# Start-up of the kernel: order of the activation and weight loads, and loading and transposing the gain columns in two parts

A Trainium2 kernel in raw Bass, reviewed for correctness before it was run.

## The reference

~~~python
import jax, jax.numpy as jnp
from jax import lax
import numpy as np
D_MODEL = 2048
BATCH = 1
SEQ = 256
DEPTH = 1
GRID_W = 64
WIN_R = 8
WIN_C = 16
ATTN_HEADS = 8
HEAD_DIM = 128
D_ATTN = ATTN_HEADS * HEAD_DIM
D_CONV = D_MODEL // 2
CONV_WIDTH = 31
CONV_PAD = CONV_WIDTH // 2
D_FF = -(-8 * D_MODEL // (3 * 256)) * 256
EPS = 1e-6
IN_SPLITS = [D_ATTN, D_ATTN, D_ATTN, D_CONV, D_CONV, D_MODEL, D_MODEL]
N_IN = sum(IN_SPLITS)
def rms_norm(x, g):
    xf = x.astype(jnp.float32)
    y = xf * lax.rsqrt(jnp.mean(xf * xf, axis=-1, keepdims=True) + EPS) * g.astype(jnp.float32)
    return y.astype(x.dtype)
def layer_norm(x, g, b):
    xf = x.astype(jnp.float32)
    mu = jnp.mean(xf, axis=-1, keepdims=True)
    xc = xf - mu
    var = jnp.mean(xc * xc, axis=-1, keepdims=True)
    y = xc * lax.rsqrt(var + EPS) * g.astype(jnp.float32) + b.astype(jnp.float32)
    return y.astype(x.dtype)
def neighbourhood_attention(q, k, v, rpb):
    B, S, H, Dh = q.shape
    rows = S // GRID_W
    kr = min(WIN_R, rows)
    kc = min(WIN_C, GRID_W)
    qg = q.reshape(B, rows, GRID_W, H, Dh)
    kg = k.reshape(B, rows, GRID_W, H, Dh)
    vg = v.reshape(B, rows, GRID_W, H, Dh)
    col = jnp.arange(GRID_W)
    col_start = jnp.clip(col - kc // 2, 0, GRID_W - kc)
    col_idx = col_start[:, None] + jnp.arange(kc)[None, :]
    dc = col_idx - col[:, None]
    rpb_cols = rpb[:, :, dc + WIN_C - 1]
    scale = HEAD_DIM ** -0.5
    def one_row(r):
        r_start = jnp.clip(r - kr // 2, 0, rows - kr)
        kb = lax.dynamic_slice_in_dim(kg, r_start, kr, axis=1)
        vb = lax.dynamic_slice_in_dim(vg, r_start, kr, axis=1)
        kw = kb[:, :, col_idx]
        vw = vb[:, :, col_idx]
        qr = lax.dynamic_index_in_dim(qg, r, axis=1, keepdims=False)
        s = jnp.einsum('bwhd,biwjhd->bhwij', qr, kw).astype(jnp.float32) * scale
        dr = r_start + jnp.arange(kr) - r
        bias = jnp.transpose(rpb_cols[:, dr + WIN_R - 1], (0, 2, 1, 3))
        s = s + bias[None].astype(jnp.float32)
        p = jax.nn.softmax(s.reshape(B, H, GRID_W, kr * kc), axis=-1)
        p = p.reshape(B, H, GRID_W, kr, kc).astype(vw.dtype)
        return jnp.einsum('bhwij,biwjhd->bwhd', p, vw)
    out = lax.map(one_row, jnp.arange(rows))
    return jnp.transpose(out, (1, 0, 2, 3, 4)).reshape(B, S, H * Dh)
def conformer_conv(a, b, w_dw, b_dw, ln_g, ln_b, w_pw):
    z = a * jax.nn.sigmoid(b)
    z = lax.conv_general_dilated(
        z, w_dw[:, None, :].astype(z.dtype), window_strides=(1,),
        padding=[(CONV_PAD, CONV_PAD)],
        dimension_numbers=('NWC', 'WIO', 'NWC'),
        feature_group_count=z.shape[-1]) + b_dw
    z = layer_norm(z, ln_g, ln_b)
    z = jax.nn.silu(z)
    return z @ w_pw
def first_inputs(seed: int = 0) -> dict:
    key = jax.random.key(seed)
    ks = jax.random.split(key, 20)
    f32 = jnp.float32
    nrm = lambda k, shape, s: jax.random.normal(k, shape, f32) * s
    gain = lambda k, n: 1.0 + 0.05 * jax.random.normal(k, (DEPTH, n), f32)
    return {
        'x': jax.random.normal(ks[0], (BATCH, SEQ, D_MODEL), f32),
        'mix_pre_g': gain(ks[1], D_MODEL),
        'mix_post_g': gain(ks[2], D_MODEL),
        'w_in': nrm(ks[3], (DEPTH, D_MODEL, N_IN), D_MODEL ** -0.5),
        'rpb': nrm(ks[4], (DEPTH, ATTN_HEADS, 2 * WIN_R - 1, 2 * WIN_C - 1), 0.1),
        'w_attn_o': nrm(ks[5], (DEPTH, D_ATTN, D_MODEL), D_ATTN ** -0.5),
        'w_dw': nrm(ks[6], (DEPTH, CONV_WIDTH, D_CONV), CONV_WIDTH ** -0.5),
        'b_dw': nrm(ks[7], (DEPTH, D_CONV), 0.02),
        'conv_ln_g': gain(ks[8], D_CONV),
        'conv_ln_b': nrm(ks[9], (DEPTH, D_CONV), 0.02),
        'w_conv_o': nrm(ks[10], (DEPTH, D_CONV, D_MODEL), D_CONV ** -0.5),
        'w_out': nrm(ks[11], (DEPTH, D_MODEL, D_MODEL), D_MODEL ** -0.5),
        'ffn_pre_g': gain(ks[12], D_MODEL),
        'ffn_post_g': gain(ks[13], D_MODEL),
        'w_gate_up': nrm(ks[14], (DEPTH, D_MODEL, 2 * D_FF), D_MODEL ** -0.5),
        'w_down': nrm(ks[15], (DEPTH, D_FF, D_MODEL), D_FF ** -0.5),
    }
def first_block(x, mix_pre_g, mix_post_g, w_in, rpb, w_attn_o, w_dw, b_dw,
              conv_ln_g, conv_ln_b, w_conv_o, w_out, ffn_pre_g, ffn_post_g,
              w_gate_up, w_down):
    B, S, D = x.shape
    split_pts = list(np.cumsum(IN_SPLITS)[:-1])
    h = x
    for l in range(DEPTH):
        u = rms_norm(h, mix_pre_g[l])
        proj = u @ w_in[l]
        q, k, v, ca, cb, ga, gb = jnp.split(proj, split_pts, axis=-1)
        q = q.reshape(B, S, ATTN_HEADS, HEAD_DIM)
        k = k.reshape(B, S, ATTN_HEADS, HEAD_DIM)
        v = v.reshape(B, S, ATTN_HEADS, HEAD_DIM)
        y_attn = neighbourhood_attention(q, k, v, rpb[l]) @ w_attn_o[l]
        y_conv = conformer_conv(ca, cb, w_dw[l], b_dw[l], conv_ln_g[l],
                                conv_ln_b[l], w_conv_o[l])
        merged = jax.nn.sigmoid(ga) * y_attn + jax.nn.sigmoid(gb) * y_conv
        h = h + rms_norm(merged @ w_out[l], mix_post_g[l])
        u = rms_norm(h, ffn_pre_g[l])
        gate, up = jnp.split(u @ w_gate_up[l], 2, axis=-1)
        f = (jax.nn.silu(gate) * up) @ w_down[l]
        h = h + rms_norm(f, ffn_post_g[l])
    return h
MIX_WIDTH = D_MODEL
DSWA_HEADS = (MIX_WIDTH // 2) // HEAD_DIM
DSWA_CONFIGS = ((128, 1), (512, 4), (2048, 16))
ROT_DIM = HEAD_DIM // 4
ROPE_THETA = 500000.0
MLA_HEADS = (MIX_WIDTH // 2) // HEAD_DIM
Q_LORA_RANK = 512
KV_LORA_RANK = 512
QK_NOPE_DIM = 128
QK_ROPE_DIM = 64
V_HEAD_DIM = 128
D_FF_2 = 4 * D_MODEL
Q_BLOCK = 128
NORM_EPS = 1e-6
NEG_INF = -1e30
A_WIDTH = DSWA_HEADS * HEAD_DIM
IN_SPLITS_2 = (A_WIDTH, 2 * A_WIDTH, 3 * A_WIDTH,
             3 * A_WIDTH + Q_LORA_RANK,
             3 * A_WIDTH + Q_LORA_RANK + KV_LORA_RANK)
IN_COLS = 3 * A_WIDTH + Q_LORA_RANK + KV_LORA_RANK + QK_ROPE_DIM
OUT_ROWS = DSWA_HEADS * HEAD_DIM + MLA_HEADS * V_HEAD_DIM
def _rmsnorm(x, gain):
    xf = x.astype(jnp.float32)
    xf = xf * lax.rsqrt(jnp.mean(xf * xf, axis=-1, keepdims=True) + NORM_EPS)
    return xf.astype(x.dtype) * gain
def _rope(x, positions, rot_dim):
    inv_freq = ROPE_THETA ** (-jnp.arange(0, rot_dim, 2, dtype=jnp.float32) / rot_dim)
    ang = positions.astype(jnp.float32)[..., None] * inv_freq
    cos = jnp.cos(ang)[:, :, None, :]
    sin = jnp.sin(ang)[:, :, None, :]
    xr = x[..., :rot_dim].astype(jnp.float32)
    x1, x2 = xr[..., : rot_dim // 2], xr[..., rot_dim // 2:]
    rot = jnp.concatenate([x1 * cos - x2 * sin, x2 * cos + x1 * sin], axis=-1)
    return jnp.concatenate([rot.astype(x.dtype), x[..., rot_dim:]], axis=-1)
def _dilated_window_attention(q, k, v, window, dilation):
    B, S, H, D = q.shape
    steps = window // dilation
    span = dilation * Q_BLOCK
    s_pad = -(-S // span) * span
    pad = ((0, 0), (0, s_pad - S), (0, 0), (0, 0))
    q, k, v = jnp.pad(q, pad), jnp.pad(k, pad), jnp.pad(v, pad)
    nb = s_pad // span
    qb = q.reshape(B, nb, Q_BLOCK, dilation, H, D)
    kb = k.reshape(B, nb, Q_BLOCK, dilation, H, D)
    vb = v.reshape(B, nb, Q_BLOCK, dilation, H, D)
    def with_prev(t):
        prev = jnp.pad(t[:, :-1], ((0, 0), (1, 0), (0, 0), (0, 0), (0, 0), (0, 0)))
        return jnp.concatenate([prev, t], axis=2)
    kc, vc = with_prev(kb), with_prev(vb)
    s = jnp.einsum('bniphd,bnjphd->bnphij', qb, kc).astype(jnp.float32) * (D ** -0.5)
    i = jnp.arange(Q_BLOCK)[:, None]
    j = jnp.arange(2 * Q_BLOCK)[None, :]
    dist = i + Q_BLOCK - j
    band = (dist >= 0) & (dist <= steps)
    first = (jnp.arange(nb) == 0)[:, None, None] & (j < Q_BLOCK)[None]
    mask = band[None] & ~first
    s = jnp.where(mask[None, :, None, None], s, NEG_INF)
    m = jnp.max(s, axis=-1, keepdims=True)
    p = jnp.exp(s - m)
    denom = jnp.sum(p, axis=-1, keepdims=True)
    o = jnp.einsum('bnphij,bnjphd->bniphd', (p / denom).astype(v.dtype), vc)
    lse = (m + jnp.log(denom))[..., 0]
    o = o.reshape(B, s_pad, H, D)[:, :S]
    lse = jnp.transpose(lse, (0, 1, 4, 2, 3)).reshape(B, s_pad, H)[:, :S]
    return o, lse
def _causal_block_attention(q, k, v, scale):
    B, S, H, Dk = q.shape
    nb = S // Q_BLOCK
    qb = q.reshape(B, nb, Q_BLOCK, H, Dk).transpose(1, 0, 2, 3, 4)
    key_pos = jnp.arange(S)
    def one_block(args):
        n, qn = args
        s = jnp.einsum('bqhd,bkhd->bhqk', qn, k).astype(jnp.float32) * scale
        q_pos = n * Q_BLOCK + jnp.arange(Q_BLOCK)
        s = jnp.where((key_pos[None, :] <= q_pos[:, None])[None, None], s, NEG_INF)
        p = jax.nn.softmax(s, axis=-1)
        return jnp.einsum('bhqk,bkhd->bqhd', p.astype(v.dtype), v)
    o = lax.map(one_block, (jnp.arange(nb), qb))
    return o.transpose(1, 0, 2, 3, 4).reshape(B, S, H, v.shape[-1])
def second_inputs(seed: int = 0) -> dict:
    key = jax.random.key(seed)
    ks = jax.random.split(key, 16)
    f32 = jnp.float32
    def w(k, shape, fan_in):
        return jax.random.normal(k, shape, f32) * (fan_in ** -0.5)
    def gain(k, n):
        return 1.0 + 0.05 * jax.random.normal(k, (DEPTH, n), f32)
    x = jax.random.normal(ks[0], (BATCH, SEQ, D_MODEL), f32)
    offset = jax.random.randint(ks[1], (BATCH, 1), 0, 2048, dtype=jnp.int32)
    positions = offset + jnp.arange(SEQ, dtype=jnp.int32)[None, :]
    return {
        "x": x,
        "positions": positions,
        "norm_attn_pre": gain(ks[2], D_MODEL),
        "norm_attn_post": gain(ks[3], D_MODEL),
        "w_in": w(ks[4], (DEPTH, D_MODEL, IN_COLS), D_MODEL),
        "q_latent_norm": gain(ks[5], Q_LORA_RANK),
        "kv_latent_norm": gain(ks[6], KV_LORA_RANK),
        "w_uq": w(ks[7], (DEPTH, Q_LORA_RANK, MLA_HEADS * (QK_NOPE_DIM + QK_ROPE_DIM)), Q_LORA_RANK),
        "w_ukv": w(ks[8], (DEPTH, KV_LORA_RANK, MLA_HEADS * (QK_NOPE_DIM + V_HEAD_DIM)), KV_LORA_RANK),
        "w_out": w(ks[9], (DEPTH, OUT_ROWS, D_MODEL), OUT_ROWS),
        "norm_mlp_pre": gain(ks[10], D_MODEL),
        "norm_mlp_post": gain(ks[11], D_MODEL),
        "w_up": w(ks[12], (DEPTH, D_MODEL, D_FF_2), D_MODEL),
        "w_down": w(ks[13], (DEPTH, D_FF_2, D_MODEL), D_FF_2),
    }
def second_block(x, positions, norm_attn_pre, norm_attn_post, w_in, q_latent_norm,
              kv_latent_norm, w_uq, w_ukv, w_out, norm_mlp_pre, norm_mlp_post,
              w_up, w_down):
    B, S, _ = x.shape
    for layer in range(DEPTH):
        h = _rmsnorm(x, norm_attn_pre[layer])
        proj = h @ w_in[layer]
        a_q, a_k, a_v, c_q, c_kv, k_r = jnp.split(proj, IN_SPLITS_2, axis=-1)
        a_q = _rope(a_q.reshape(B, S, DSWA_HEADS, HEAD_DIM), positions, ROT_DIM)
        a_k = _rope(a_k.reshape(B, S, DSWA_HEADS, HEAD_DIM), positions, ROT_DIM)
        a_v = a_v.reshape(B, S, DSWA_HEADS, HEAD_DIM)
        outs, lses = [], []
        for window, dilation in DSWA_CONFIGS:
            o, lse = _dilated_window_attention(a_q, a_k, a_v, window, dilation)
            outs.append(o)
            lses.append(lse)
        alpha = jax.nn.softmax(jnp.stack(lses, axis=0), axis=0)
        a_out = jnp.sum(alpha[..., None].astype(a_v.dtype) * jnp.stack(outs, axis=0), axis=0)
        c_q = _rmsnorm(c_q, q_latent_norm[layer])
        q_b = (c_q @ w_uq[layer]).reshape(B, S, MLA_HEADS, QK_NOPE_DIM + QK_ROPE_DIM)
        q_nope, q_rope = q_b[..., :QK_NOPE_DIM], q_b[..., QK_NOPE_DIM:]
        q_rope = _rope(q_rope, positions, QK_ROPE_DIM)
        c_kv = _rmsnorm(c_kv, kv_latent_norm[layer])
        kv = (c_kv @ w_ukv[layer]).reshape(B, S, MLA_HEADS, QK_NOPE_DIM + V_HEAD_DIM)
        k_nope, v_b = kv[..., :QK_NOPE_DIM], kv[..., QK_NOPE_DIM:]
        k_rope = _rope(k_r[:, :, None, :], positions, QK_ROPE_DIM)
        q_full = jnp.concatenate([q_nope, q_rope], axis=-1)
        k_full = jnp.concatenate(
            [k_nope, jnp.broadcast_to(k_rope, (B, S, MLA_HEADS, QK_ROPE_DIM))], axis=-1)
        b_out = _causal_block_attention(q_full, k_full, v_b,
                                        (QK_NOPE_DIM + QK_ROPE_DIM) ** -0.5)
        mixed = jnp.concatenate([a_out.reshape(B, S, DSWA_HEADS * HEAD_DIM),
                                 b_out.reshape(B, S, MLA_HEADS * V_HEAD_DIM)], axis=-1)
        x = x + _rmsnorm(mixed @ w_out[layer], norm_attn_post[layer])
        h = _rmsnorm(x, norm_mlp_pre[layer])
        u = jnp.square(jax.nn.relu(h @ w_up[layer]))
        x = x + _rmsnorm(u @ w_down[layer], norm_mlp_post[layer])
    return x
def setup_inputs(seed=0):
    out = dict(first_inputs(seed))
    for name, value in second_inputs(seed + 1).items():
        if name != "x":
            out[name + "_2"] = value
    return out
def reference(
    x, mix_pre_g, mix_post_g, w_in, rpb, w_attn_o, w_dw, b_dw, conv_ln_g, conv_ln_b, w_conv_o,
    w_out, ffn_pre_g, ffn_post_g, w_gate_up, w_down, positions_2, norm_attn_pre_2,
    norm_attn_post_2, w_in_2, q_latent_norm_2, kv_latent_norm_2, w_uq_2, w_ukv_2, w_out_2,
    norm_mlp_pre_2, norm_mlp_post_2, w_up_2, w_down_2,
):
    x = first_block(
        x, mix_pre_g, mix_post_g, w_in, rpb, w_attn_o, w_dw, b_dw, conv_ln_g, conv_ln_b,
        w_conv_o, w_out, ffn_pre_g, ffn_post_g, w_gate_up, w_down,
    )
    return second_block(
        x, positions_2, norm_attn_pre_2, norm_attn_post_2, w_in_2, q_latent_norm_2,
        kv_latent_norm_2, w_uq_2, w_ukv_2, w_out_2, norm_mlp_pre_2, norm_mlp_post_2, w_up_2,
        w_down_2,
    )
_drawn_inputs = setup_inputs
def setup_inputs(seed=0):
    import zlib
    import numpy as np
    out = dict(_drawn_inputs(seed))
    spreads = {}
    factors = {'q_latent_norm_2': 5.379, 'kv_latent_norm_2': 2.881}
    for name, (base, spread) in spreads.items():
        noise = np.random.default_rng([zlib.crc32(name.encode()), seed]).standard_normal(out[name].shape)
        drawn = base * np.exp(spread * noise) if base else spread * noise
        out[name] = __import__('jax').numpy.asarray(drawn.astype(out[name].dtype))
    for name, factor in factors.items():
        out[name] = (out[name] * factor).astype(out[name].dtype)
    return out
~~~

## The kernel before

This version passed the check below.

Parts that the change does not touch are left out, as marked.

~~~python
from contextlib import ExitStack
import concourse.bass as bass
from concourse import mybir
F32 = mybir.dt.float32
F32R = mybir.dt.float32r
I32 = mybir.dt.int32
ACT = mybir.ActivationFunctionType
ALU = mybir.AluOpType
AX_X = mybir.AxisListType.X
P = 128
T = 256
D = 2048
H = 8
DH = 128
D_CONV = 1024
TAPS = 31
PAD = TAPS // 2
D_FF = 5632
D_FF2 = 8192
RANK = 512
ROPE_A = 32
ROPE_B = 64
EPS = 1e-6
N = 512
AHEAD = 4
SCALE_A = DH ** -0.5
SCALE_B = (DH + ROPE_B) ** -0.5
STAGES = [("conv_in", 2, 16), ("qkv", 3, 16), ("gates", 4, 16), ("merge", 4, 8), ("out1", 2, 16),
          ("ff1", 11, 16), ("down1", 2, 44), ("latent", 1, 16), ("krope", 1, 1), ("aq", 1, 16),
          ("up_lat", 7, 2), ("akv", 2, 16), ("out2", 2, 16), ("up2a", 4, 16), ("down2a", 2, 32), ("up2b", 4, 16),
          ("down2b", 2, 32)]
C0 = {}
TOTAL = 0
for _name, _pairs, _per in STAGES:
    C0[_name] = TOTAL
    TOTAL += _pairs * _per
A0, B0 = {}, {}
_a = _b = 0
for _name, _na, _nb in [("conv_in", 2, 0), ("qkv", 3, 3), ("gates", 4, 4), ("merge", 4, 0), ("out1", 1, 1),
                        ("ff1", 11, 0), ("down1", 1, 1), ("latent", 0, 0), ("aq", 1, 1), ("up_lat", 4, 3),
                        ("akv", 2, 2), ("out2", 2, 2), ("up2a", 4, 4), ("down2a", 2, 2), ("up2b", 4, 4), ("down2b", 2, 2)]:
    A0[_name], B0[_name] = _a, _b
    _a += _na
    _b += _nb
_sums = [("x", 8), ("out1", 8), ("h1", 8), ("down1", 8), ("h2", 8), ("latent", 4), ("out2", 8), ("h3", 8),
         ("down2", 8)]
SUMS = {n: sum(k for _, k in _sums[:i + 1]) for i, (n, _) in enumerate(_sums)}
ORDER = [2, 3, 0, 1]
PERM = [2 * q + i for q in ORDER for i in range(2)]
G0 = {"x": 0, "z": 4, "merged": 6, "h1": 10, "f": 14, "h2": 25, "latent": 29, "h3": 31, "u0": 35, "u1": 43,
      "end": 51}
HEADS2 = [(8 + i, 3 * i) for i in range(H)] + [(16 + i, 26 + 2 * i) for i in range(H)]
OUT2 = [(1, 0, 1), (1, 1, 1), (0, 0, 1), (0, 1, 1), (0, 0, 0), (0, 1, 0), (1, 0, 0), (1, 1, 0)]
def head_steps(slot, offset):
    return [n for n, first in HEADS2 if first + offset == slot]
GAINS = [("mix_pre_g", 16), ("ffn_pre_g", 16), ("norm_attn_pre_2", 16), ("norm_mlp_pre_2", 16),
         ("q_latent_norm_2", 4), ("kv_latent_norm_2", 4), ("conv_ln_g", 8), ("conv_ln_b", 8), ("b_dw", 8)]
GC = {}
_c = 0
for _name, _n in GAINS:
    GC[_name] = _c
    _c += _n
NGAIN = _c
TWO_PI = 6.283185307179586
PI_LO = 3.1415925
def build(nc, a, out):
    ctx = ExitStack()
    def sb(name, shape, dt=F32, c=ctx):
        return c.enter_context(nc.sbuf_tensor(name, shape, dt))
    def sem(name):
        return ctx.enter_context(nc.semaphore(name))
    raw = sb("raw", [P, 4, 1024])
    hi = sb("hi", [P, 4, 1024], F32R)
    lo = sb("lo", [P, 4, 1024], F32R)
    xh = sb("xh", [P, 16, T], F32R)
    xl = sb("xl", [P, 16, T], F32R)
    st = sb("st", [P, 2, 2, N])
    sg = sb("sg", [P, 2, N])
    ident = sb("ident", [P, P])
    ones = sb("ones", [P, P])
    gcol = sb("gcol", [P, NGAIN])
    ssq = sb("ssq", [P, 10, 2, 4])
    stat = sb("stat", [P, 10, 4, 2])
    nmx = sb("nmx", [P, 2])
    rsum = sb("rsum", [P, 2, 2])
    rinv = sb("rinv", [P, 2])
    s1 = ExitStack()
    gates = sb("gates", [P, 2, 4096], c=s1)
    qkv = sb("qkv", [P, 2, 3072], c=s1)
    cacc = sb("cacc", [P, 8, T], c=s1)
    oh = sb("oh", [P, 8, T], F32R, c=s1)
    ol = sb("ol", [P, 8, T], F32R, c=s1)
    bias = sb("bias", [P, 2, T], c=s1)
    bflip = sb("bflip", [P, 2, T], c=s1)
    qkt1 = sb("qkt1", [P, 2, T], c=s1)
    prob1 = sb("prob1", [P, 2, T], c=s1)
    pt1 = sb("pt1", [P, 2, T], c=s1)
    ost1 = sb("ost1", [P, 2, DH], c=s1)
    wdw = sb("wdw", [P, 8, 32], c=s1)
    maskna = sb("maskna", [P, 64], c=s1)
    ptmp = sb("ptmp", [P, 2, T], c=s1)
    s1a = ExitStack()
    csq = sb("csq", [P, 8, T], c=s1a)
    s1a.close()
    cl = sb("cl", [P, 8, T], F32R, c=s1)
    s1b = ExitStack()
    zt = sb("zt", [P, 8, T + 2 * PAD], c=s1b)
    s1b.close()
    ch = sb("ch", [P, 8, T], F32R, c=s1)
    s1.close()
    s0 = ExitStack()
    xin = sb("xin", [P, 2, D], c=s0)
    gload = sb("gload", [P, P], c=s0)
    dwload = sb("dwload", [32, D_CONV], c=s0)
    rload = sb("rload", [P, 32], c=s0)
# ... lines 116 to 121 left out
    fl = sb("fl", [P, 44, T], F32R, c=s2)
    s2.close()
    s3 = ExitStack()
    aqkv = sb("aqkv", [P, 2, 3072], c=s3)
    uq = sb("uq", [P, 2, 1536], c=s3)
    ukv = sb("ukv", [P, 2, 2048], c=s3)
    lh = sb("lh", [P, 8, T], F32R, c=s3)
    ll = sb("ll", [P, 8, T], F32R, c=s3)
    kr = sb("kr", [P, 2, ROPE_B], c=s3)
    krt = sb("krt", [ROPE_B, T], c=s3)
    qrt = sb("qrt", [ROPE_B, T], c=s3)
    masks = sb("masks", [P, 2, 2, T], c=s3)
    qkt2 = sb("qkt2", [P, 2, T], c=s3)
    rtmp = sb("rtmp", [P, 4, 256], c=s3)
    prob2 = sb("prob2", [P, 2, T], c=s3)
    pt2 = sb("pt2", [P, 2, T], c=s3)
    ost2 = sb("ost2", [P, 2, DH], c=s3)
    ang = sb("ang", [P, 5, 2, 48], c=s3)
    posi = sb("posi", [P, 2], I32, c=s3)
    posf = sb("posf", [P, 2], c=s3)
    invf = sb("invf", [P, 48], c=s3)
    s3.close()
    s4 = ExitStack()
    uh = sb("uh", [P, 32, T], F32R, c=s4)
    ul = sb("ul", [P, 32, T], F32R, c=s4)
    acc = sb("acc", [P, 2, D], c=s4)
    s4.close()
    psA = ctx.enter_context(nc.psum_tensor("psA", [P, 2, N], F32))
    psB = ctx.enter_context(nc.psum_tensor("psB", [P, 2, N], F32))
    psT = ctx.enter_context(nc.psum_tensor("psT", [P, 2, N], F32))
    ps6 = ctx.enter_context(nc.psum_tensor("ps6", [P, N], F32))
    ps7 = ctx.enter_context(nc.psum_tensor("ps7", [P, N], F32))
    raw_in = [sem(f"raw_in{i}") for i in range(4)]
    hi_ready = sem("hi_ready")
    lo_ready = sem("lo_ready")
    used = sem("used")
    a_free = sem("a_free")
    b_free = sem("b_free")
    tsrc = sem("tsrc")
    tdone = sem("tdone")
    thi = sem("thi")
    tlo = sem("tlo")
    x_in = [sem(f"x_in{i}") for i in range(4)]
    id_in = sem("id_in")
    gl_in = sem("gl_in")
    dw_in = sem("dw_in")
    rp_in = sem("rp_in")
    mk_in = sem("mk_in")
    rp_out = sem("rp_out")
    bias_in = sem("bias_in")
    hres_in = sem("hres_in")
    gp_in = sem("gp_in")
    c2_in = sem("c2_in")
    zeroed = sem("zeroed")
    cols_t = sem("cols_t")
    cols_e = sem("cols_e")
    acs = sem("acs")
    var_ok = sem("var_ok")
    sq_ok = sem("sq_ok")
    rs_ok = sem("rs_ok")
    mrg = sem("mrg")
    tap = sem("tap")
    ptap = sem("ptap")
    mu_ok = sem("mu_ok")
    xc_ok = sem("xc_ok")
    csq_ok = sem("csq_ok")
    cv_ok = sem("cv_ok")
    cvv = sem("cvv")
    cvs = sem("cvs")
    xn_ok = sem("xn_ok")
    sil_ok = sem("sil_ok")
    ch_ok = sem("ch_ok")
    cl_ok = sem("cl_ok")
    bias_ok = sem("bias_ok")
    qk_t = sem("qk_t")
    qk_e = sem("qk_e")
    sc_ok = sem("sc_ok")
    sm_ok = sem("sm_ok")
    mx_ok = sem("mx_ok")
    ex_ok = sem("ex_ok")
    p_t = sem("p_t")
    p_e = sem("p_e")
    pv_ok = sem("pv_ok")
    ri_ok = sem("ri_ok")
    o_ok = sem("o_ok")
    o_t = sem("o_t")
    o_hi = sem("o_hi")
    o_lo = sem("o_lo")
    kr_e = sem("kr_e")
    kr_t = sem("kr_t")
    krt_ok = sem("krt_ok")
    ang_ok = sem("ang_ok")
    sin_ok = sem("sin_ok")
    rot = sem("rot")
    out_in = sem("out_in")
    vec = sem("vec")
    acc_ok = sem("acc_ok")
    rpb_tab = nc.dram_tensor("rpb_padded", (120, 128), F32).ap()
    def wview(w):
        return w.rearrange("(c k p) n -> c p k n", k=2, p=P)
    w_in, w_ao, w_co, w_out = (wview(a[n][0]) for n in ("w_in", "w_attn_o", "w_conv_o", "w_out"))
    w_gu, w_dn, w_in2 = (wview(a[n][0]) for n in ("w_gate_up", "w_down", "w_in_2"))
    w_uq, w_ukv, w_out2 = (wview(a[n][0]) for n in ("w_uq_2", "w_ukv_2", "w_out_2"))
    w_up2, w_dn2 = (wview(a[n][0]) for n in ("w_up_2", "w_down_2"))
    w_kr = a["w_in_2"][0].rearrange("(k p) n -> p k n", p=P)[:, :, 4096:4096 + ROPE_B]
    x_v = a["x"][0].rearrange("(m p) d -> p m d", p=P)
    out_v = out[0].rearrange("(m p) d -> p m d", p=P)
    block = ctx.enter_context(nc.Block())
    def flat(v):
        return v.rearrange("p a b -> p (a b)")
    def backwards(v):
        step, count = v.ap[-1]
        return bass.AP(v.tensor, v.offset + step * (count - 1), [list(d) for d in v.ap[:-1]] + [[-step, count]])
    def raw_value(b, per, it):
        return 16 * (b // 4 + 1) + 4 * per * it
    @block.sync
    def _(sp):
        for q in range(4):
            sp.dma_start(xin[:, :, N * q:N * q + N], x_v[:, :, N * q:N * q + N]).then_inc(x_in[q], 16)
            if q == 0:
                sp.dma_start(ident[:], a["ident"]).then_inc(id_in, 16)
        def load(b, per, i, src):
            if not isinstance(i, int) or b + per * i >= 4:
                sp.wait_ge(lo_ready, i * per + (b - 3))
            sp.dma_start(raw[:, b % 4, :].rearrange("p (k n) -> p k n", k=2), src).then_inc(raw_in[b % 4], 16)
        def pair(name, per, i, wa, ca, wb, cb, step, k0=0, perm=None):
            b = C0[name] - per
            for half, (w, c) in enumerate(((wa, ca), (wb, cb))):
                for k in range(per // 2):
                    load(b + half * per // 2 + k, per, i,
                         w[k0 + (perm[k] if perm else k), :, :, bass.ds(i * step + (c - step), N) if step else slice(c, c + N)])
        for j in range(2):
            b = C0["conv_in"] + 16 * j
            for i in range(2):
                for k in range(8):
                    c = 3072 + 1024 * (1 - i) + N * j
                    load(b + 8 * i + k, 0, 0, w_in[k, :, :, c:c + N])
        with sp.Fori(1, 4) as i:
            pair("qkv", 16, i, w_in, 0, w_in, N, 1024)
        with sp.Fori(1, 5) as i:
            pair("gates", 16, i, w_in, 5120, w_in, 5120 + N, 1024)
        with sp.Fori(1, 5) as i:
            pair("merge", 8, i, w_ao, 0, w_co, 0, N)
        with sp.Fori(1, 3) as i:
            pair("out1", 16, i, w_out, 0, w_out, N, 1024)
        with sp.Fori(1, 12) as i:
            pair("ff1", 16, i, w_gu, 0, w_gu, D_FF, N, perm=PERM)
        with sp.Fori(1, 3) as i:
            pair("down1", 44, i, w_dn, 0, w_dn, N, 1024)
        pair("latent", 16, 1, w_in2, 3072, w_in2, 3584, 0, perm=PERM)
        sp.wait_ge(lo_ready, C0["krope"] - 3)
        sp.dma_start(raw[:, C0["krope"] % 4, :].rearrange("p (k n) -> p k n", k=16), w_kr)\
            .then_inc(raw_in[C0["krope"] % 4], 16)
        pair("aq", 16, 1, w_in2, 0, w_in2, N, 0, perm=PERM)
        for i in range(7):
            w, c = (w_uq, N * i) if i < 3 else (w_ukv, N * (i - 3))
            for k in range(2):
                load(C0["up_lat"] + 2 * i + k, 0, 0, w[k, :, :, c:c + N])
        for i in (1, 2):
            pair("akv", 16, i, w_in2, 1024, w_in2, 1024 + N, 1024, perm=PERM)
        for g, (j, bank, rows) in enumerate(OUT2):
            c = 1024 * j + N * bank
            for k in range(4):
                load(C0["out2"] + 4 * g + k, 0, 0, w_out2[4 * rows + k, :, :, c:c + N])
        for half, (up, dn) in enumerate((("up2a", "down2a"), ("up2b", "down2b"))):
            with sp.Fori(1, 5) as i:
                pair(up, 16, i, w_up2, 4096 * half, w_up2, 4096 * half + N, 1024, perm=PERM)
            with sp.Fori(1, 3) as i:
                pair(dn, 32, i, w_dn2, 0, w_dn2, N, 1024, k0=16 * half)
        for i, g in enumerate((3, 0, 1, 2)):
            sp.wait_ge(tsrc, G0["end"] - 3 + i)
            sp.dma_start(out_v[:, :, N * g:N * g + N], hres[:, :, N * g:N * g + N]).then_inc(out_in, 16)
        sp.wait_ge(out_in, 64)
    @block.gpsimd
    def _(pool):
        col = 0
        for name, n in GAINS:
            pool.dma_start(gload[col:col + n, :], a[name][0].rearrange("(k p) -> k p", p=P)).then_inc(gl_in, 16)
            col += n
        nc.gpsimd.memset(rpad[:], 0.0).then_inc(zeroed, 1)
        nc.gpsimd.memset(dwload[:], 0.0).then_inc(zeroed, 1)
        nc.gpsimd.memset(zt[:], 0.0).then_inc(zeroed, 1)
        nc.gpsimd.memset(ones[:], 1.0 / D_CONV).then_inc(zeroed, 1)
        pool.wait_ge(zeroed, 2)
        pool.dma_start(dwload[0:TAPS, :], a["w_dw"][0]).then_inc(dw_in, 16)
        pool.dma_start(maskna[:], a["mask_na"]).then_inc(mk_in, 16)
        pool.dma_start(rload[0:120, 0:31], a["rpb"][0].rearrange("h r c -> (h r) c")).then_inc(rp_in, 16)
        pool.wait_ge(rp_in, 16)
        pool.wait_ge(zeroed, 1)
        nc.gpsimd.tensor_copy(rpad[0:120, 48:79], backwards(rload[0:120, 0:31])).then_inc(zeroed, 1)
        pool.wait_ge(zeroed, 5)
        pool.dma_start(rpb_tab, rpad[0:120, :]).then_inc(rp_out, 16)
        pool.wait_ge(rp_out, 16)
        pool.wait_ge(mk_in, 16)
        maskq = maskna[:, 0:64].unsqueeze(1).to_broadcast([P, 8, 64])
        def head_bias(h):
            for r in range(4):
                src = bass.AP(rpb_tab.tensor, (15 * h + 7 - r) * 128, [[1, 64], [128, 4], [1, 64]])
                dst = bflip[64 * (r % 2):64 * (r % 2) + 64, r // 2, :].rearrange("p (i c) -> p i c", i=4)
                pool.dma_start(dst, src).then_inc(bias_in, 16)
            pool.wait_ge(bias_in, 64 * (h + 1))
            if h >= 1:
                pool.wait_ge(sm_ok, h)
            nc.gpsimd.tensor_tensor(bias[:].rearrange("p m (i c) -> p (m i) c", c=64),
                                    backwards(bflip[:].rearrange("p m (i c) -> p (m i) c", c=64)),
                                    maskq, ALU.add).then_inc(bias_ok, 1)
            pool.wait_ge(bias_ok, h + 1)
        head_bias(0)
        pool.wait_ge(cols_e, 2)
        pool.wait_ge(tlo, G0["z"] + 2)
        wide = [P, 2, T]
        nc.gpsimd.tensor_tensor(cacc[:, 6:8, :], zt[:, 6:8, 0:T], wdw[:, 6:8, 0:1].to_broadcast(wide),
                                ALU.mult).then_inc(ptap, 1)
        pool.wait_ge(ptap, 1)
        b_dw = gcol[:, GC["b_dw"] + 6:GC["b_dw"] + 8].unsqueeze(2).to_broadcast(wide)
        nc.gpsimd.tensor_tensor(cacc[:, 6:8, :], cacc[:, 6:8, :], b_dw, ALU.add).then_inc(ptap, 1)
        with pool.Fori(1, TAPS) as i:
            pool.wait_ge(ptap, i * 2)
            nc.gpsimd.tensor_tensor(ptmp[:], zt[:, 6:8, bass.ds(i, T)],
                                    wdw[:, 6:8, bass.ds(i, 1)].to_broadcast(wide), ALU.mult).then_inc(ptap, 1)
            pool.wait_ge(ptap, i * 2 + 1)
            nc.gpsimd.tensor_tensor(cacc[:, 6:8, :], cacc[:, 6:8, :], ptmp[:], ALU.add).then_inc(ptap, 1)
        for h in range(1, H):
            head_bias(h)
        pool.wait_ge(tsrc, G0["h1"] - 4)
        pool.dma_start(hres[:], x_v).then_inc(hres_in, 16)
        pool.dma_start(gpost[:], a["mix_post_g"].partition_broadcast(P)).then_inc(gp_in, 16)
        pool.wait_ge(tsrc, G0["f"] - 4)
# ... lines 350 to 390 left out
    def _(act):
# ... lines 392 to 404 left out
        def group_hi(g, dst, gain=None, when=None):
# ... lines 406 to 409 left out
            for j in range(4):
                ins = nc.scalar.activation(dst[:, j, :], psT[:, j // 2, T * (j % 2):T * (j % 2) + T], ACT.Copy,
                                           scale=gcol[:, gain + j:gain + j + 1])
            ins.then_inc(thi, 1)
        roots = [0]
# ... lines 415 to 418 left out
        def rstd(k, m):
            return stat[:, k, 3, m:m + 1]
        act.wait_ge(cols_e, 1)
        for g in range(4):
            group_hi(g, xh[:, 4 * g:4 * g + 4, :], GC["mix_pre_g"] + 4 * g)
            split(2 * g)
            split(2 * g + 1)
        for q in range(4):
            act.wait_ge(x_in[q], 16)
            for m in range(2):
                square(xin[:, m, N * q:N * q + N], sg[:, m, :], ssq[:, 0, m, q:q + 1])
        root(0)
        for j in range(2):
# ... lines 432 to 489 left out
        for j in range(4):
            b = C0["gates"] + 16 * j
            for c in range(16):
# ... lines 493 to 514 left out
                if j == 2 and c == 13:
                    act.wait_ge(xn_ok, 1)
                    for t in range(8):
                        ins = nc.scalar.activation(cacc[:, t, :], cacc[:, t, :], ACT.Silu,
                                                   bias=gcol[:, GC["conv_ln_b"] + t:GC["conv_ln_b"] + t + 1],
                                                   scale=gcol[:, GC["conv_ln_g"] + t:GC["conv_ln_g"] + t + 1])
                    ins.then_inc(sil_ok, 1)
                if j == 3 and c == 1:
# ... lines 523 to 691 left out
    def _(v):
        chain = [0]
        def link(ins):
            chain[0] += 1
            ins.then_inc(vec, 1)
            v.wait_ge(vec, chain[0])
        def split(b, per=0, it=0):
            if b >= TOTAL:
                return
            v.wait_ge(hi_ready, b + per * it + 1)
            nc.vector.tensor_tensor(lo[:, b % 4, :], raw[:, b % 4, :], hi[:, b % 4, :].bitcast(F32),
                                    ALU.subtract).then_inc(lo_ready, 1)
        def group_lo(g, dst_l, dst_h, gain=None, when=None):
            v.wait_ge(thi, g + 1 if when is None else when)
            if gain is None:
                nc.vector.tensor_tensor(flat(dst_l), flat(psT[:]), flat(dst_h).bitcast(F32),
                                        ALU.subtract).then_inc(tlo, 1)
                return
            for j in range(4):
                ins = nc.vector.scalar_tensor_tensor(
                    out=dst_l[:, j, :], in0=psT[:, j // 2, T * (j % 2):T * (j % 2) + T],
                    scalar=gcol[:, gain + j:gain + j + 1], in1=dst_h[:, j, :].bitcast(F32),
                    op0=ALU.mult, op1=ALU.subtract)
            ins.then_inc(tlo, 1)
        roots = [0]
        def variance(k, width, parts, need):
            v.wait_ge(acs, need)
            link(nc.vector.tensor_reduce(stat[:, k, 1, :], ssq[:, k, :, 0:parts], AX_X, ALU.add))
            nc.vector.tensor_scalar(stat[:, k, 0, :], stat[:, k, 1, :], 1.0 / width, EPS, ALU.mult,
                                    ALU.add).then_inc(var_ok, 1)
        def inverse_root(var, root_, y, t, dst):
            link(nc.vector.reciprocal(y, root_))
            link(nc.vector.tensor_tensor(t, y, y, ALU.mult))
            link(nc.vector.tensor_tensor(t, t, var, ALU.mult))
            link(nc.vector.tensor_scalar(t, t, -0.5, 1.5, ALU.mult, ALU.add))
            return nc.vector.tensor_tensor(dst, y, t, ALU.mult)
        def finish(k):
            v.wait_ge(sq_ok, roots[0] + 1)
            roots[0] += 1
            inverse_root(stat[:, k, 0, :], stat[:, k, 1, :], stat[:, k, 2, :], stat[:, k, 1, :],
                         stat[:, k, 3, :]).then_inc(rs_ok, 1)
            v.wait_ge(rs_ok, roots[0])
        def rstd(k, m):
            return stat[:, k, 3, m:m + 1]
        v.wait_ge(cols_t, 1)
        nc.vector.tensor_copy(gcol[:], ps7[:, 0:NGAIN]).then_inc(cols_e, 1)
        v.wait_ge(cols_e, 1)
        for g in range(4):
            group_lo(g, xl[:, 4 * g:4 * g + 4, :], xh[:, 4 * g:4 * g + 4, :], GC["mix_pre_g"] + 4 * g)
            split(2 * g)
            split(2 * g + 1)
        variance(0, D, 4, SUMS["x"])
        finish(0)
        def z_out(g, t):
            v.wait_ge(thi, g + 1)
            v.wait_ge(zeroed, 3)
            nc.vector.tensor_copy(zt[:, t:t + 2, PAD:PAD + T],
                                  psT[:, 1, :].rearrange("p (a t) -> p a t", a=2)).then_inc(tlo, 1)
        for j in range(2):
            b = C0["conv_in"] + 16 * j
            for c in range(16):
                if j == 1 and c == 1:
                    z_out(G0["z"], 2)
                if j == 1 and c == 3:
                    v.wait_ge(cols_t, 2)
                    nc.vector.tensor_copy(flat(wdw[:]), ps6[:, 0:256]).then_inc(cols_e, 1)
                if c == 15:
                    v.wait_ge(used, b + 16)
                    v.wait_ge(a_free, A0["conv_in"] + j + 1)
                    for m in range(2):
                        ins = nc.vector.scalar_tensor_tensor(out=st[:, j, m, :], in0=psB[:, m, :],
                                                             scalar=rstd(0, m), in1=sg[:, m, :],
                                                             op0=ALU.mult, op1=ALU.mult)
                    ins.then_inc(tsrc, 1)
                if j or c >= 4:
                    split(b + c + AHEAD)
        def conv_taps(slot):
            if slot >= 2 * TAPS:
                return
            i = slot % TAPS
            for r in range(3):
                ct = 3 * (slot // TAPS) + r
                if i == 0:
                    c = GC["b_dw"] + ct
                    nc.vector.tensor_scalar(cacc[:, ct, :], zt[:, ct, 0:T], wdw[:, ct, 0:1], gcol[:, c:c + 1],
                                            ALU.mult, ALU.add).then_inc(tap, 1)
                else:
                    v.wait_ge(tap, 3 * slot + r - 2)
                    nc.vector.scalar_tensor_tensor(out=cacc[:, ct, :], in0=zt[:, ct, i:i + T],
                                                   scalar=wdw[:, ct, i:i + 1], in1=cacc[:, ct, :], op0=ALU.mult,
                                                   op1=ALU.add).then_inc(tap, 1)
        v.wait_ge(cols_e, 2)
        for c in range(48):
            if c == 1:
                z_out(G0["z"] + 1, 6)
            if c == 2:
                v.wait_ge(tlo, G0["z"] + 2)
            conv_taps(c)
            split(C0["qkv"] + c + AHEAD)
        def softmax(n, prob, scale, bias_, first=False):
            v.wait_ge(sc_ok, n + 1)
            if not first:
                v.wait_ge(p_t, n)
            nc.vector.scalar_tensor_tensor(out=flat(prob[:]), in0=ps7[:], scalar=scale, in1=bias_,
                                           op0=ALU.mult, op1=ALU.add).then_inc(sm_ok, 1)
            v.wait_ge(sm_ok, n + 1)
            nc.vector.tensor_reduce(nmx[:], prob[:], AX_X, ALU.max, negate=True).then_inc(mx_ok, 1)
        def o_out(n, ost, first=False, ps=ps7):
            v.wait_ge(pv_ok, n + 1)
            if not first:
# ... lines 802 to 1068 left out
        for q in range(3):
            for m in range(2):
                part = hres[:, m, N * q:N * q + N]
                ins = nc.vector.scalar_tensor_tensor(out=part, in0=acc[:, m, N * q:N * q + N], scalar=rstd(9, m),
                                                     in1=part, op0=ALU.mult, op1=ALU.add)
            ins.then_inc(tsrc, 1)
    @block.tensor
    def _(pe):
        def chunk(out_, x_h, x_l, kts, first, last, b, per=0, it=0):
            pe.wait_ge(lo_ready, b + per * it + 1)
            for i, k in enumerate(kts):
                w_h, w_l = hi[:, b % 4, N * i:N * i + N], lo[:, b % 4, N * i:N * i + N]
                for m in range(2):
                    s_h, s_l = x_h[:, k, P * m:P * m + P], x_l[:, k, P * m:P * m + P]
                    nc.tensor.matmul(out_[:, m, :], s_h, w_h, start=(first and i == 0), stop=False)
                    nc.tensor.matmul(out_[:, m, :], s_h, w_l, start=False, stop=False)
                    ins = nc.tensor.matmul(out_[:, m, :], s_l, w_h, start=False, stop=(last and i == 1))
            ins.then_inc(used, 1)
        def group_t(g, src, when=None):
            if not (isinstance(g, int) and g == 0):
                pe.wait_ge(tlo, g)
            if when is not None:
                pe.wait_ge(tsrc, when)
            for j in range(4):
                for m in range(2):
                    ins = nc.tensor.transpose(psT[:, j // 2, T * (j % 2) + P * m:T * (j % 2) + P * m + P],
                                              src[:, m, P * j:P * j + P], ident[:])
            ins.then_inc(tdone, 1)
        def pair(name, per, it, x_h, x_l, a_wait, b_wait, hook=None, perm=None, k0=0, start=None):
            half = per // 2
            for c in range(per):
                if start is not None:
                    start(c)
                for first, ps, wait in ((0, psA, a_wait), (half, psB, b_wait)):
                    if c == first and wait is not None:
                        pe.wait_ge(*wait)
                k = c % half
                kk = 2 * (perm[k] if perm else k)
                chunk(psB if c >= half else psA, x_h, x_l, (kk, kk + 1), k == 0, k == half - 1, C0[name] + c,
                      per, it)
                if hook is not None:
                    hook(c)
        pe.wait_ge(id_in, 16)
        pe.wait_ge(x_in[0], 16)
        group_t(0, xin[:, :, 0:N])
        pe.wait_ge(gl_in, 16 * len(GAINS))
        nc.tensor.transpose(ps7[:, 0:NGAIN], gload[0:NGAIN, :], ident[0:NGAIN, 0:NGAIN]).then_inc(cols_t, 1)
        def x_start(c):
            if c % 2 == 0 and c < 8:
                g = c // 2
                pe.wait_ge(tlo, g + 1)
                if g < 3:
                    pe.wait_ge(x_in[g + 1], 16)
                    group_t(g + 1, xin[:, :, N * g + N:N * g + 2 * N])
        def z_hook(g):
            return lambda c: group_t(g, st[:, g - G0["z"], :, :], when=g - 3) if c == 1 else None
        def pair_at(off, *args, **kw):
            C0["_"] = off
            pair("_", *args, **kw)
        pair("conv_in", 16, 0, xh, xl, None, None, start=x_start)
        pe.wait_ge(dw_in, 16)
        for t in range(8):
            ins = nc.tensor.transpose(ps6[:, 32 * t:32 * t + 32], dwload[:, P * t:P * t + P], ident[0:32, 0:32])
        ins.then_inc(cols_t, 1)
        pair_at(C0["conv_in"] + 16, 16, 0, xh, xl, (a_free, 1), (tsrc, 1), z_hook(4))
        pair("qkv", 16, 0, xh, xl, (a_free, A0["qkv"]), (tsrc, 2), z_hook(5))
        with pe.Fori(1, 3) as it:
            pair("qkv", 16, it, xh, xl, (a_free, it + A0["qkv"]), (b_free, it + B0["qkv"]))
        def qk_turn(n, q_of, k_of, bank6):
            if bank6 is not None:
                pe.wait_ge(*bank6)
            for i, of in enumerate((q_of, k_of)):
                for m in range(2):
                    ins = nc.tensor.transpose(ps6[:, T * i + P * m:T * i + P * m + P], of(m), ident[:])
            return ins
        def scores(n, qkt, bank7, rope_=False):
            pe.wait_ge(qk_e, n + 1)
            if bank7 is not None:
                pe.wait_ge(*bank7)
            for m in range(2):
                ins = nc.tensor.matmul(ps7[:, T * m:T * m + T], qkt[:, 0, P * m:P * m + P], qkt[:, 1, :],
                                       start=True, stop=not rope_)
                if rope_:
                    ins = nc.tensor.matmul(ps7[:, T * m:T * m + T], qrt[:, P * m:P * m + P], krt[:],
                                           start=False, stop=True)
            ins.then_inc(sc_ok, 1)
        def p_turn(n, prob, ps, free):
            pe.wait_ge(ex_ok, n + 1)
            if free is not None:
                pe.wait_ge(*free)
            for k in range(2):
                for m in range(2):
                    ins = nc.tensor.transpose(ps[:, T * k + P * m:T * k + P * m + P], prob[:, m, P * k:P * k + P],
                                              ident[:])
            ins.then_inc(p_t, 1)
        def values(n, pt, ps, v_of, free=None):
            pe.wait_ge(p_e, n + 1)
            if free is not None:
                pe.wait_ge(*free)
            for m in range(2):
                for k in range(2):
                    ins = nc.tensor.matmul(ps[:, DH * m:DH * m + DH], pt[:, k, P * m:P * m + P], v_of(k),
                                           start=(k == 0), stop=(k == 1))
            ins.then_inc(pv_ok, 1)
        def o_turn(n, ost, ps, free):
            pe.wait_ge(o_ok, n + 1)
            if free is not None:
                pe.wait_ge(*free)
            for m in range(2):
                ins = nc.tensor.transpose(ps[:, P * m:P * m + P], ost[:, m, :], ident[:])
            ins.then_inc(o_t, 1)
        for j in range(4):
            def hook(c, j=j):
# ... lines 1182 to 1194 left out
                if s == 7:
                    values(n, pt1, ps7, lambda k: qkv[:, k, 2048 + DH * n:2048 + DH * n + DH])
                if j == 2 and c == 0:
                    pe.wait_ge(tap, 6 * TAPS)
# ... lines 1199 to 1201 left out
                    for t in range(8):
                        ins = nc.tensor.matmul(psT[:, 0, 0:T], ones[:], cacc[:, t, :], start=(t == 0),
                                               stop=(t == 7))
                    ins.then_inc(mu_ok, 1)
                if j == 2 and c == 5:
                    pe.wait_ge(csq_ok, 1)
                    for t in range(8):
                        ins = nc.tensor.matmul(psT[:, 1, 0:T], ones[:], csq[:, t, :], start=(t == 0),
                                               stop=(t == 7))
                    ins.then_inc(cv_ok, 1)
# ... lines 1212 to 1255 left out
        for m in range(2):
            for k in range(16):
                w_h, w_l = hi[:, s, ROPE_B * k:ROPE_B * k + ROPE_B], lo[:, s, ROPE_B * k:ROPE_B * k + ROPE_B]
                dst = ps6[:, ROPE_B * m:ROPE_B * m + ROPE_B]
                nc.tensor.matmul(dst, xh[:, k, P * m:P * m + P], w_h, start=(k == 0), stop=False)
                nc.tensor.matmul(dst, xh[:, k, P * m:P * m + P], w_l, start=False, stop=False)
                ins = nc.tensor.matmul(dst, xl[:, k, P * m:P * m + P], w_h, start=False, stop=(k == 15))
        ins.then_inc(used, 1)
        def lat_hook(c):
# ... lines 1265 to 1276 left out
        for m in range(2):
            ins = nc.tensor.transpose(psT[0:ROPE_B, 0, P * m:P * m + P], kr[:, m, :], ident[:])
        ins.then_inc(kr_t, 1)
        def heads_slot(slot):
# ... lines 1281 to 1299 left out
            for n in head_steps(slot, 0):
# ... lines 1301 to 1306 left out
                if n < 16:
# ... lines 1308 to 1313 left out
                    for m in range(2):
                        ins = nc.tensor.transpose(psT[0:ROPE_B, 0, T + P * m:T + P * m + P],
                                                  uq[:, m, 192 * h + DH:192 * h + DH + ROPE_B], ident[:])
                else:
                    h = n - 16
# ... lines 1319 to 1326 left out
        for g, (j, bank, rows) in enumerate(OUT2):
# ... lines 1328 to 1332 left out
            if g >= 6:
                for m in range(2):
                    nc.tensor.matmul(ps[:, m, :], ident[:], ukv[:, m, N * bank:N * bank + N], start=True, stop=False)
            for k in range(4):
                if g == 4:
# ... lines 1338 to 1362 left out
def shape_constants():
# ... lines 1364 to 1372 left out
    return {
        "ident": np.eye(P, dtype=np.float32),
        "mask_na": np.tile(np.where(window, 0.0, -1e30), (2, 1)).astype(np.float32),
        "log_count": np.where(count > 0, np.log(np.maximum(count, 1)), -1e30).astype(np.float32),
# ... lines 1377 to 1379 left out
def kernel(**inputs):
# ... lines 1381 to 1386 left out
    for name, array in {**inputs, **shape_constants()}.items():
# ... lines 1388 to 1391 left out
        aps[name] = nc.dram_tensor(f"in_{name}", arr.shape, _mybir.dt.from_np(arr.dtype), kind="ExternalInput").ap()
    out = nc.dram_tensor("out_0", (1, T, D), _mybir.dt.float32, kind="ExternalOutput").ap()
# ... lines 1394 to 1397 left out
~~~

## The change

The first matmuls should start sooner. Only the `mix_pre_g` columns are needed to scale the first normalised activations, so that gain gets its own semaphore `g1_in` and is transposed and copied first. The other eight gains are transposed after the first conv_in pass, beside the depthwise weights. On the sync queue the x quarters are interleaved with the first weight chunks, so that the first weights do not queue behind all of x.

~~~diff
--- before.py
+++ after.py
@@ -60,8 +60,9 @@
 for _name, _n in GAINS:
     GC[_name] = _c
     _c += _n
 NGAIN = _c
+FIRST = GAINS[0][1]
 TWO_PI = 6.283185307179586
 PI_LO = 3.1415925
 def build(nc, a, out):
     ctx = ExitStack()
@@ -162,8 +163,9 @@
     thi = sem("thi")
     tlo = sem("tlo")
     x_in = [sem(f"x_in{i}") for i in range(4)]
     id_in = sem("id_in")
+    g1_in = sem("g1_in")
     gl_in = sem("gl_in")
     dw_in = sem("dw_in")
     rp_in = sem("rp_in")
     mk_in = sem("mk_in")
@@ -235,12 +237,8 @@
     def raw_value(b, per, it):
         return 16 * (b // 4 + 1) + 4 * per * it
     @block.sync
     def _(sp):
-        for q in range(4):
-            sp.dma_start(xin[:, :, N * q:N * q + N], x_v[:, :, N * q:N * q + N]).then_inc(x_in[q], 16)
-            if q == 0:
-                sp.dma_start(ident[:], a["ident"]).then_inc(id_in, 16)
         def load(b, per, i, src):
             if not isinstance(i, int) or b + per * i >= 4:
                 sp.wait_ge(lo_ready, i * per + (b - 3))
             sp.dma_start(raw[:, b % 4, :].rearrange("p (k n) -> p k n", k=2), src).then_inc(raw_in[b % 4], 16)
@@ -249,12 +247,18 @@
             for half, (w, c) in enumerate(((wa, ca), (wb, cb))):
                 for k in range(per // 2):
                     load(b + half * per // 2 + k, per, i,
                          w[k0 + (perm[k] if perm else k), :, :, bass.ds(i * step + (c - step), N) if step else slice(c, c + N)])
+        def load_x(q):
+            sp.dma_start(xin[:, :, N * q:N * q + N], x_v[:, :, N * q:N * q + N]).then_inc(x_in[q], 16)
+        load_x(0)
+        sp.dma_start(ident[:], a["ident"]).then_inc(id_in, 16)
         for j in range(2):
             b = C0["conv_in"] + 16 * j
             for i in range(2):
                 for k in range(8):
+                    if j == 0 and i == 0 and k in (1, 2, 3):
+                        load_x(k)
                     c = 3072 + 1024 * (1 - i) + N * j
                     load(b + 8 * i + k, 0, 0, w_in[k, :, :, c:c + N])
         with sp.Fori(1, 4) as i:
             pair("qkv", 16, i, w_in, 0, w_in, N, 1024)
@@ -295,9 +299,10 @@
     @block.gpsimd
     def _(pool):
         col = 0
         for name, n in GAINS:
-            pool.dma_start(gload[col:col + n, :], a[name][0].rearrange("(k p) -> k p", p=P)).then_inc(gl_in, 16)
+            pool.dma_start(gload[col:col + n, :], a[name][0].rearrange("(k p) -> k p", p=P))\
+                .then_inc(gl_in if col else g1_in, 16)
             col += n
         nc.gpsimd.memset(rpad[:], 0.0).then_inc(zeroed, 1)
         nc.gpsimd.memset(dwload[:], 0.0).then_inc(zeroed, 1)
         nc.gpsimd.memset(zt[:], 0.0).then_inc(zeroed, 1)
@@ -733,9 +738,9 @@
             v.wait_ge(rs_ok, roots[0])
         def rstd(k, m):
             return stat[:, k, 3, m:m + 1]
         v.wait_ge(cols_t, 1)
-        nc.vector.tensor_copy(gcol[:], ps7[:, 0:NGAIN]).then_inc(cols_e, 1)
+        nc.vector.tensor_copy(gcol[:, 0:FIRST], ps7[:, 0:FIRST]).then_inc(cols_e, 1)
         v.wait_ge(cols_e, 1)
         for g in range(4):
             group_lo(g, xl[:, 4 * g:4 * g + 4, :], xh[:, 4 * g:4 * g + 4, :], GC["mix_pre_g"] + 4 * g)
             split(2 * g)
@@ -753,8 +758,9 @@
                 if j == 1 and c == 1:
                     z_out(G0["z"], 2)
                 if j == 1 and c == 3:
                     v.wait_ge(cols_t, 2)
+                    nc.vector.tensor_copy(gcol[:, FIRST:], ps7[:, FIRST:NGAIN])
                     nc.vector.tensor_copy(flat(wdw[:]), ps6[:, 0:256]).then_inc(cols_e, 1)
                 if c == 15:
                     v.wait_ge(used, b + 16)
                     v.wait_ge(a_free, A0["conv_in"] + j + 1)
@@ -1110,10 +1116,10 @@
                     hook(c)
         pe.wait_ge(id_in, 16)
         pe.wait_ge(x_in[0], 16)
         group_t(0, xin[:, :, 0:N])
-        pe.wait_ge(gl_in, 16 * len(GAINS))
-        nc.tensor.transpose(ps7[:, 0:NGAIN], gload[0:NGAIN, :], ident[0:NGAIN, 0:NGAIN]).then_inc(cols_t, 1)
+        pe.wait_ge(g1_in, 16)
+        nc.tensor.transpose(ps7[:, 0:FIRST], gload[0:FIRST, :], ident[0:FIRST, 0:FIRST]).then_inc(cols_t, 1)
         def x_start(c):
             if c % 2 == 0 and c < 8:
                 g = c // 2
                 pe.wait_ge(tlo, g + 1)
@@ -1125,9 +1131,11 @@
         def pair_at(off, *args, **kw):
             C0["_"] = off
             pair("_", *args, **kw)
         pair("conv_in", 16, 0, xh, xl, None, None, start=x_start)
+        pe.wait_ge(gl_in, 16 * (len(GAINS) - 1))
         pe.wait_ge(dw_in, 16)
+        nc.tensor.transpose(ps7[:, 0:NGAIN], gload[0:NGAIN, :], ident[0:NGAIN, 0:NGAIN])
         for t in range(8):
             ins = nc.tensor.transpose(ps6[:, 32 * t:32 * t + 32], dwload[:, P * t:P * t + P], ident[0:32, 0:32])
         ins.then_inc(cols_t, 1)
         pair_at(C0["conv_in"] + 16, 16, 0, xh, xl, (a_free, 1), (tsrc, 1), z_hook(4))
~~~

## The check

The check is the build for the chip, then a run in the instruction-level simulator with its race detector on. The run must end, and the outputs must be finite and agree with the reference within bounds. The ways it can end:

A. it passes
B. a data race: two accesses to the same memory (SBUF, PSUM or DRAM) that nothing orders, a PSUM bank conflict among them
C. a semaphore race: a wait that different increments can meet, or an increment or clear that is not ordered with a wait and can change what the wait sees
D. deadlock or hang: instructions wait on each other for ever, whether the build finds the cycle, the simulator stops, or the run times out
E. NaN or inf turns up in an output or on the way
F. wrong values: finite, but they differ from the reference by more than the check allows
G. a read of memory that was never written or still holds another tile's data, or an access out of bounds
H. the build refuses the kernel: no space, an operand or instruction that the hardware rules do not allow, or a check of the builder such as low-precision accumulation
I. the chip stops the program with an error

## The review, before the run

**PSUM bank ps7, now written twice (most exposed).** PE writes `ps7[:, 0:FIRST]`, DVE copies it out, and after conv_in pass 0 PE writes `ps7[:, 0:NGAIN]`, which covers the same 16 columns again.
- The second write must follow DVE's first read. DVE's copy increments `cols_e`, and DVE waits on it before `group_lo(0)`, which increments `tlo`. PE's `x_start(0)` waits `tlo >= 1`, and the second transpose comes later in PE order. The overwrite and the bank are therefore ordered.
- DVE's second read, `ps7[:, FIRST:NGAIN]`, follows `v.wait_ge(cols_t, 2)`. That increment sits on the last of eight ps6 transposes, which PE issues after the gain transpose. PE completes in order, and the kernel already relies on an increment on the last of a series.
- The next visible use of ps7 is attention scores in the gates stage. Before that, PE's qkv pass waits `(tsrc, 2)`. DVE raises this at j = 1, c = 15, after the c = 3 copy, so the read cannot overlap a score write.

**gcol in two pieces.** FIRST = 16 and NGAIN = 64 + 8 + 24 = 96.
- The early readers are ACT `group_hi` and DVE `group_lo` for x. They use `GC["mix_pre_g"] + 4 * g` plus 0 to 3, which is columns 0 to 15, all written before `cols_e` 1.
- `b_dw` is read by Pool after `pool.wait_ge(cols_e, 2)` and by DVE's `conv_taps` after `v.wait_ge(cols_e, 2)`. The unsignalled gcol copy precedes the wdw copy that raises `cols_e` to 2 on the same engine. `group_lo` uses the same pattern, with only the last of four instructions signalling.
- `conv_ln_g` and `conv_ln_b` are read by ACT after `xn_ok`, long afterwards. `ffn_pre_g` and later gains depend on still later DVE results. The z path (`z_out`) applies no gain. No visible reader touches columns 16 to 95 too early.

**Semaphore counts.** `gl_in if col else g1_in` sends the first DMA to `g1_in` (16) and the other eight to `gl_in` (128). PE waits 16 and `16 * (len(GAINS) - 1)` = 128. Each wait needs every increment of its semaphore, so a partial DMA count cannot satisfy it. `cols_t` and `cols_e` still reach 2, each from one engine in order.

**gload lifetime.** It is now read later, after conv_in pass 0. Its s0 memory overlays s1: xin takes 16 KiB per partition and gload the next 512 bytes, both inside `gates` (32 KiB). `gates` belongs to the later gates stage, and dwload, in the same region, was already read at this later point. Rows 16 to 95 are being filled while PE reads rows 0 to 15, so those accesses are disjoint.

**Sync queue.** The order is x0, ident, w0, x1, w1, x2, w2, x3, w3, w4. Loads below b = 4 carry no wait, so all x quarters are issued before the first `lo_ready` wait. w4 needs `lo_ready >= 1`, from `split(0)`, which needs only x0, ident, the first gain and w0. Each x quarter is loaded once on its own `x_in[q]`, and PE and ACT wait for each quarter.

**Deadlock.** After pass 0 PE waits `gl_in` and `dw_in`. Pool's gain DMAs wait for nothing, and the dwload DMA waits only for Pool's memsets. DVE's c = 3 wait on `cols_t` 2 sits where it was.

**Shapes and initialisation.** `[16,128]` with a 16 × 16 identity gives `[128,16]`. All 96 gload rows are written before the full transpose. The fp32 copies move the same values as before, so numerics are unchanged.

**Least trust.** The reuse of ps7, together with omitted lines that might wait on the old `gl_in` total or use ps7 early. Nothing shown suggests either.

Chances: A 94%, B 2%, C 0.5%, D 1%, E 0.5%, F 0.5%, G 0.5%, H 0.5%, I 0.5%.

Forecast: A.

## The result

The version passed the check.

## Which parts matter

Each of these was run through the same check:

- the change without its part at lines 253 to 257 (from `for j in range(2):`) of the kernel before: deadlocked ("DeadlockException: Deadlock detected! / simulate(): machine quiescent with 6 timeline(s) still parked — deadlock: /   core 0 I-2167: parked on SemWait { wait: SyncWait { sync_type: semaphore, id: 130, ant_name: Some("cols_e"), wait_mode: sem_ge_imm, wait_value: Some(2), wait_reg: None }, receive_overhead_ns: 8 }")
- the change without its part at lines 1114 to 1130 (from `pe.wait_ge(gl_in, 16 * len(GAINS))`) of the kernel before: deadlocked ("DeadlockException: Deadlock detected! / simulate(): machine quiescent with 8 timeline(s) still parked — deadlock: /   core 0 I-2172: parked on SemWait { wait: SyncWait { sync_type: semaphore, id: 130, ant_name: Some("cols_e"), wait_mode: sem_ge_imm, wait_value: Some(2), wait_reg: None }, receive_overhead_ns: 8 }")

## Why

The change moves two kinds of start-up work, and each move is spread over more than one part of the change: the loads are deleted in one place and issued again in another, and the gain increments and the waits on them change separately. The two ablation runs show that these parts depend on each other.

**The x loads and `ident`.** Another part of the change deletes the old loop over `q` at the top of the sync block. The part at lines 253 to 257 puts those loads back: `load_x(0)`, the `ident` load, and `load_x(k)` for k = 1, 2, 3. Without it, nothing shown fills `xin` or `ident`.
- PE's first statement, `pe.wait_ge(id_in, 16)`, then cannot be met. It stands before every PE increment of `cols_t`.
- DVE stands at `v.wait_ge(cols_t, 1)`, before its first `cols_e` increment.
- The printed waiter wants `cols_e` >= 2. Of the waits shown, that fits Pool's `pool.wait_ge(cols_e, 2)`, because DVE's own wait for 2 lies behind its `cols_t` wait. Pool waits for DVE, DVE for PE, and PE for a load that is never issued.

In the full version the placement also holds. `load` waits on `lo_ready` only from b = 4 on, and all four x quarters are issued before that. The load at b = 4 waits for 1, which comes from `split(0)` behind `group_lo` of group 0, and that needs no quarter of x but the first. The load at b = 6 waits for 3. The third split stands behind `group_lo` of group 1, whose transpose PE issues after `pe.wait_ge(x_in[g + 1], 16)`. Issuing quarter 1 behind that load would close a cycle (not run).

**The gain semaphores.** `.then_inc(gl_in if col else g1_in, 16)` sends 16 to `g1_in` and 8 × 16 = 128 to `gl_in`. The new waits ask for 16 and `16 * (len(GAINS) - 1)` = 128. With the PE part left out, PE still asks `gl_in` for 16 × 9 = 144 while only 128 ever arrives. PE stops before the first `cols_t` increment, DVE and Pool stand behind it as above, and the run deadlocked.

**Two writes to `ps7`.** DVE's first copy raises `cols_e`, and DVE waits for it before the first `group_lo`, which raises `tlo`. PE's `x_start` waits `tlo` >= 1 ahead of the second gain transpose, so the rewrite follows the read. DVE reads the rest after `v.wait_ge(cols_t, 2)`. That increment is on the last ps6 transpose, which PE issues after the gain transpose. The qkv pass's `(tsrc, 2)` wait, met at DVE's j = 1, c = 15, keeps PE's later ps7 writes behind the c = 3 copy.

The second transpose rewrites all 96 columns from partition 0. A transpose of only the remaining rows would start at partition 16. The Trainium skill's TensorE page ("TensorE: Matmul & The Clock Gate") places operands at start partitions 0, 32, 64 or 96 (not run).

**Two writes to `gcol`.** The early readers use columns 0 to 15 only. The copy of columns 16 to 95 stands before the `wdw` copy that raises `cols_e` to 2, and both `b_dw` readers wait for 2. If the two copies were swapped and the increment left on `wdw`, `cols_e` at 2 would no longer cover the `gcol` copy. Pool's read of `b_dw` would then rest on its next wait, `pool.wait_ge(tlo, G0["z"] + 2)`, whose sixth increment DVE raises in the qkv loop, after both copies (not run).

**Not settled.** The gcol and ps7 orderings were only exercised in the passing run; no run removed them. Whether the start is faster is not shown.

## On a chip

The pass shows order and values but no time, so any gain from the interleaved loads is open; no timing is shown. The unsignalled `gcol` copy and the unsignalled gain transpose rest on each engine finishing in order: the Trainium skill's PSUM page ("PSUM — Partial Sum Buffer") states strict FIFO queues for VectorE and matmuls completing in program order, but no chip run is shown.

## The review in hindsight

The forecast was right. Two steps decided it. One was the sync order "x0, ident, w0, x1, w1, x2, w2, x3, w3, w4" with no `lo_ready` wait before b = 4. The other was the count of 16 on `g1_in` and 128 on `gl_in`, matched to the new waits.

The ablation runs bear on both: without the relocated loads, or with PE's old total of 144, the kernel deadlocks. The first removes the loads altogether, so it does not test their order. The review ranked `ps7` as the most exposed place and closed it through the chain `cols_e`, `tlo`, `x_start`. No run tests that chain by removing it, but the code supports it and the check raised nothing. No real flaw is visible.

## What to carry to other kernels

When a group of DMAs is split over two semaphores, recount every wait on the old one: a total left at the old value can never be met, and the run above deadlocked on exactly that. When loads are moved within a queue, check that each is still issued once, and find the first wait in that queue that depends on their data. The waiter in a deadlock message may be several engines away from the missing increment, so follow the chain back to the first wait nobody can satisfy.
